# A change to a kernel

A Trainium2 kernel in raw Bass. Each change is traced through the code before it is run; then its result is given, and at the end why.

## The inputs

From the reference program:

~~~python
D_MODEL = 1024
BATCH = 1
SEQ = 256
DEPTH = 1
NORM_EPS = 1e-6
N_BRANCHES = 4
BRANCH_WIDTH = 512
D_FF = 4 * D_MODEL
Q_BLOCK = 128
DN_HEADS = 4
DN_HEAD_DIM = 128
DN_CONV = 4
DN_CHUNK = 64
MLA_HEADS = 4
MLA_Q_RANK = 256
MLA_KV_RANK = 128
MLA_NOPE = 128
MLA_ROPE = 64
MLA_V = 128
MLA_QK_DIM = MLA_NOPE + MLA_ROPE
ROPE_THETA = 10000.0
SG_GROUPS = 4
SG_GROUP_DIM = 128
SG_CHUNK = 128
FOX_HEADS = 4
FOX_HEAD_DIM = 128
IN_SPLITS = (
    3 * DN_HEADS * DN_HEAD_DIM,
    DN_HEADS * DN_HEAD_DIM,
    DN_HEADS,
    DN_HEADS,
    MLA_Q_RANK,
    MLA_KV_RANK,
    MLA_ROPE,
    SG_GROUPS * SG_GROUP_DIM,
    SG_GROUPS * SG_GROUP_DIM,
    3 * FOX_HEADS * FOX_HEAD_DIM,
    FOX_HEADS,
    N_BRANCHES * D_MODEL,
)
D_IN = sum(IN_SPLITS)
DEPTH_2 = 2
PLE_DIM = 256
N_EVEN = (DEPTH_2 + 1) // 2
N_ODD = DEPTH_2 // 2
SSD_HEADS = 16
SSD_HEAD_DIM = 64
SSD_INNER = SSD_HEADS * SSD_HEAD_DIM
SSD_GROUPS = 2
SSD_HPG = SSD_HEADS // SSD_GROUPS
SSD_STATE = 128
def setup_inputs(seed=0):
    out = dict(first_inputs(seed))
    for name, value in second_inputs(seed + 1).items():
        if name != "x":
            out[name + "_2"] = value
    return out
def setup_inputs(seed=0):
    import zlib
    import numpy as np
    out = dict(_drawn_inputs(seed))
    spreads = {}
    factors = {'mla_q_norm_g': 5.233,
     'mla_kv_norm_g': 3.37,
     'mla_qk_q_g': 5.053,
     'mla_qk_k_g': 5.242,
     'fox_q_norm_g': 4.035,
     'fox_k_norm_g': 4.323,
     'ssd_conv_b_2': 8.0,
     'ssd_d_2': 47.886,
     'ssd_norm_w_2': 200.0,
     'b_qkv_2': 8.0,
     'attn_sinks_2': 8.0,
     'b_o_2': 5.099,
     'b_ple_gate_2': 8.0,
     'dn_a_log': 32.6,
     'sg_v_norm_g': 3.476,
     'dn_dt_bias': 8.0,
     'dn_out_norm_g': 3.189}
    for name, (base, spread) in spreads.items():
        noise = np.random.default_rng([zlib.crc32(name.encode()), seed]).standard_normal(out[name].shape)
        drawn = base * np.exp(spread * noise) if base else spread * noise
        out[name] = jnp.asarray(drawn.astype(out[name].dtype))
    for name, factor in factors.items():
        out[name] = (out[name] * factor).astype(out[name].dtype)
    return out
~~~

## The kernel

This version passes the check below. Parts that the changes do not touch are left out, as marked.

~~~python
from contextlib import ExitStack
import numpy as np
import concourse.bass as bass
from concourse import mybir
F32 = mybir.dt.float32
F32R = mybir.dt.float32r
I32 = mybir.dt.int32
ACT = mybir.ActivationFunctionType
ALU = mybir.AluOpType
AX_X = mybir.AxisListType.X
P = 128
TOK = 256
NT = TOK // P
D = 1024
KD = D // P
BANK = 512
NEG = -1.0e30
DN_H = 4
DH = 128
W = 512
MLA_QR, MLA_KVR, NOPE, ROPE = 256, 128, 128, 64
QK = NOPE + ROPE
DFF = 4096
IN_SIZES = (3 * W, W, DN_H, DN_H, MLA_QR, MLA_KVR, ROPE, W, W, 3 * W, DN_H, 4 * D)
(O_DN, O_Z, O_A, O_B, O_CQ, O_CKV, O_KR, O_SU, O_SV, O_FOX, O_FF, O_GATE) = (
    [sum(IN_SIZES[:i]) for i in range(len(IN_SIZES))])
ABC = O_SU - O_A
SSD_H, SSD_D, SSD_N, SSD_G = 16, 64, 128, 2
XBC = SSD_H * SSD_D + 2 * SSD_G * SSD_N
DFF2 = ((8 * D + 3 * 256 - 1) // (3 * 256)) * 256
KF2 = DFF2 // P
PLE = 256
AH, AKV, AD = 16, 4, 64
M_XBC, M_DT, M_B = D, D + XBC, D + XBC + SSD_H
M_C, M_H = M_B + D, M_B + 2 * D
ALPHA = 4 ** 0.25
ZA, ZB = 336, 344
UK = 2
RAW = 5
SPLIT = 6
APART = 4
AHEAD = SPLIT - 1
PARTIAL = ("aq0a", "aka", "mo0a", "mo1a", "ao0a", "ao1a", "ao0b", "ao1b")
CONTINUED = ("aq0", "ak", "mo0b", "mo1b", "ao0b", "ao1b", "ao0c", "ao1c")
def pieces(c0, width):
    if width == ABC + DN_H:
        return (c0, ABC), (O_FF, DN_H)
    if width == SSD_H + ZA:
        return (c0, SSD_H), (0, ZA)
    return ((c0, width),)
def gemm_plan():
# ... lines 52 to 60 left out
    def gates(i):
        for c in range(2):
            g.append((f"gate{i}_{c}", "w_in", KD, O_GATE + i * D + c * W, W, "T"))
    def branch(i):
        for c in range(2):
            g.append((f"br{i}_{c}", f"w_branch{i}", 4, c * W, W, "T"))
# ... lines 67 to 81 left out
    for c in range(3):
        if c == 2:
            g.append(("dt", "w_in_mix", KD, M_DT, SSD_H + ZA, "T"))
        g.append((f"xbc{c}", "w_in_mix", KD, M_XBC + c * W, W, "F"))
    for c in range(2):
# ... lines 87 to 122 left out
TURNS = (("x1", KD), ("oa", 4), ("cqkv", 3), ("merged", KD), ("x2", KD), ("x3", KD), ("p0", 2), ("y", KD),
         ("x4", KD), ("x5", KD), ("x6", KD), ("p1", 2), ("x7", KD), ("x8", KD))
HALVES = 4
def turn_plan():
    plan, at = {}, 0
    for name, nf in TURNS:
        n = -(-nf // 2)
        plan[name] = (at, n, nf)
        at += n
    return plan
CONST = {}
def const_table():
    i = np.arange(P)
    same = (i[:, None] // 64) == (i[None, :] // 64)
    parts = {
# ... lines 138 to 142 left out
        "tri64": (i[:, None] <= i[None, :]) & same,
        "blk64": same, "tri": i[:, None] <= i[None, :], "ones": np.ones((P, P)),
        "strict": i[:, None] < i[None, :],
        "causal0": np.where(i[None, :] <= i[:, None], 0.0, NEG),
# ... lines 147 to 163 left out
CONST_ARRAY = const_table()
HEAD_COLS = CONST["ident"][0] + P
ROWS_A = (("norm1_g", 8), ("mla_q_norm_g", 2), ("mla_kv_norm_g", 1), ("fox_q_norm_g", 1), ("fox_k_norm_g", 1),
          ("dn_conv_w", 48), ("norm2_g", 8), ("sg_v_norm_g", 4))
ROWS_B = (("ssd_conv_w", 48), ("ssd_conv_b", 12), ("sc_conv_w", 24), ("ssd_norm_w", 8), ("b_qk", 10))
HEADS = (("dn_dt_bias", 4), ("dn_a_log", 4), ("fox_f_bias", 4), ("ssd_dt_bias", 16), ("ssd_a_log", 16),
         ("ssd_d", 16), ("attn_sinks", 16))
def starts(table):
    out, at = {}, 0
    for n, k in table:
        out[n] = at
        at += k
    return out, at
def build(nc, a, out):
# ... lines 178 to 182 left out
    C = CONST
    ctx = ExitStack()
    with ctx:
        def sb(name, shape, dt=F32, where=None):
            return (where or ctx).enter_context(nc.sbuf_tensor(name, shape, dt))
        def sem(name):
            return ctx.enter_context(nc.semaphore(name))
# ... lines 190 to 192 left out
        X = sb("X", [P, NT, D])
# ... lines 194 to 211 left out
        def con(name):
            at, n = C[name]
            return ct[:, at:at + n]
        ident = con("ident")
        ones = con("ones")
        eps6, eps5 = con("eps6"), con("eps5")
        def span(first, last):
            return ct[:, C[first][0]:C[last][0] + C[last][1]]
        def headv(name):
            at = head_at[name]
            return heads[:, at:at + dict(HEADS)[name]]
        def acol(name, j=0):
            return colA[:, rows_a[name] + j:rows_a[name] + j + 1]
        def bcol(name, j=0):
            return colB[:, rows_b[name] + j:rows_b[name] + j + 1]
# ... lines 227 to 306 left out
        m3a.close()
        still = sb("still", [P, W], mybir.dt.bfloat16)
        lnr = sb("lnr", [P, 5, D])
        pin = sb("pin", [P, NT, PLE])
# ... lines 311 to 358 left out
        acc = ctx.enter_context(nc.psum_tensor("acc", [P, 2, NT, BANK], F32))
        pm = ctx.enter_context(nc.psum_tensor("pm", [P, 4, BANK], F32))
        names = """p0_in f_rows x_in x1_in id_in r_in eye c_in k_in w_hi w_lo w_used evac0 evac1 t_pe t_hi t_lo rstd xn cols dn_sq
            still dn_l2 dn_rn dn_qkn sp_in sp_e dn_g dn_gc dn_gcs dn_gex dn_rows dn_e0 dn_egr dn_e dn_kk dn_lt dn_kv
            dn_vb dn_y1 dn_ml dn_xn dn_zg dn_t1 dn_t1c dn_pq dn_y dn_uw dn_uws sc_ws sc_vn sc_su sc_s dn_osq dn_oss dn_orn dn_o
            m_cn m_cn2 m_in m_sqs m_ss m_rn m_ang m_cs m_rope m_tn m_tnc m_tr m_trc a_sc a_s a_e a_p a_pt a_ptc
# ... lines 365 to 368 left out
        S = {n: sem(n) for n in names}
        s_raw = [sem(f"s_raw{i}") for i in range(RAW)]
        evac = (S["evac0"], S["evac1"])
        def evac_at(name):
            return evac[chunks[name][0] % 2], chunks[name][6]
# ... lines 374 to 377 left out
        def landed(name):
            return chunks[name][2]
        def begun(name, n):
            return chunks[name][1] + n
        def branch_tiles(i):
            at = 4 * (0, 0, 1, 1)[i]
            return slice(at, at + 4)
        def accT(name):
            n, _, _, _, w, _, _ = chunks[name]
            return acc[:, n % 2, :, 0:w]
        def accF(name):
            n, _, _, _, w, _, _ = chunks[name]
            return acc[:, n % 2].rearrange("p b (f t) -> p (b f) t", t=TOK)[:, 0:w // P, :]
        GATES = (0, 2, 1, 3)
        def row_bank(hb):
            return (0, 1, 3)[hb % 3]
        def scores(st):
            return pm[:, 2 * (st % 2):2 * (st % 2) + 2, 0:3 * P]
        def scores_sinks(st):
            return pm[:, 2 * (st % 2):2 * (st % 2) + 2, 0:3 * P + 2]
        def heads_tiles(br, st):
            at = branch_tiles((1, 3)[st // 2]).start + 2 * (st % 2)
            return br[:, at:at + 2, :].rearrange("p a b -> p (a b)")
        def score_side(st, i):
            at = 3 * P + 8 * i
            return pm[:, 2 * (st % 2), at:at + 4].rearrange("p (h j) -> p h j", h=2)
        FILLED = [begun("aq1", 1), begun("aq1", 2), begun("ao0a", 0), begun("ao1a", 0), begun("ao0b", 0),
                  begun("ao1b", 0), begun("ao0c", 0), begun("ao0c", 1)]
        def diag(j):
            return slice(64 * j, 64 * j + 64)
        def own(first, j):
            return pm[diag(j), first:first + 2, :].rearrange("p a (k s) -> p (a k) s", s=P)[:, :, diag(j)]
        def by_tile(ap):
            return ap.rearrange("p (k s) -> p k s", s=64)
        def level_end(s):
            return begun("fv", s + 2) if s < 3 else begun("sv", s - 2)
# ... lines 414 to 436 left out
        def _(pool):
            nc.gpsimd.memset(still[:], 1.0).then_inc(S["still"], 1)
            for u, (w, k, nk, c0, width) in enumerate(units):
                pool.wait_ge(S["w_hi"], u + 1)
                nc.gpsimd.tensor_tensor(wlo[:, u % SPLIT, 0:nk, 0:width], raw[:, u % RAW, 0:nk, 0:width],
                                        whi[:, u % SPLIT, 0:nk, 0:width].bitcast(F32),
                                        ALU.subtract).then_inc(S["w_lo"], 1)
        @block.scalar
        def _(act):
            seq = [0]
            def link(ins):
                seq[0] += 1
                ins.then_inc(S["act_seq"], 1)
                act.wait_ge(S["act_seq"], seq[0])
            def fn(out_, in_, func, **k):
                return nc.scalar.activation(out_, in_, func, **k)
            def logs():
                nc.scalar.preload_act_table_set("natural_log_exp_and_others")
            split = [0]
            def high_halves(until):
                while split[0] < min(until, len(units)):
                    u = split[0]
                    w, k, nk, c0, width = units[u]
                    act.wait_ge(s_raw[u % RAW], 16 * arrived[u])
                    if u >= SPLIT:
                        act.wait_ge(S["w_used"], u - SPLIT + 1)
                    fn(whi[:, u % SPLIT, 0:nk, 0:width], raw[:, u % RAW, 0:nk, 0:width],
                       ACT.Copy).then_inc(S["w_hi"], 1)
                    split[0] += 1
            def ready(name):
                high_halves(landed(name) + AHEAD)
                act.wait_ge(S["w_used"], landed(name))
            def leave(name, out_, func=ACT.Copy):
                ready(name)
                view = accF(name) if chunks[name][5] == "F" else accT(name)
                fn(out_, view, func).then_inc(evac_at(name)[0], 1)
            def turn(name, hi, gain=None, first=0, stop=None):
                g0, n, nf = turns[name]
                for g in range(first, n if stop is None else stop):
                    k = min(2, nf - 2 * g)
                    act.wait_ge(S["t_pe"], g0 + g + 1)
                    bank = pm[:, (g0 + g) % 4, 0:k * TOK].rearrange("p (f t) -> p f t", t=TOK)
                    if gain is None:
                        fn(hi[:, 2 * g:2 * g + k, :], bank, ACT.Copy).then_inc(S["t_hi"], 1)
                    else:
                        for f in range(k):
                            last = fn(hi[:, 2 * g + f, :], bank[:, f, :], ACT.Copy, scale=gain(2 * g + f))
                        last.then_inc(S["t_hi"], 1)
            def turn_tile(name, hi, t):
                g0 = turns[name][0]
                for h in range(2):
                    g = g0 + 2 * t + h
                    act.wait_ge(S["t_pe"], g + 1)
                    bank = pm[:, g % 4, :].rearrange("p (f t) -> p f t", t=P)
                    fn(hi[:, 4 * h:4 * h + 4, t * P:(t + 1) * P], bank, ACT.Copy).then_inc(S["t_hi"], 1)
            def rstd(out_, in_, n, eps, k=1):
                link(fn(out_, in_, ACT.Ln, scale=1.0 / n, bias=eps))
                return fn(out_, out_, ACT.Exp, scale=-0.5)
# ... lines 495 to 519 left out
            def silu(j):
                act.wait_ge(*evac_at(("dq", "dk", "dv")[j]))
                return fn(qkv[:, 4 * j:4 * j + 4, :], qkv[:, 4 * j:4 * j + 4, :], ACT.Silu)
# ... lines 523 to 605 left out
            def gate(i, c):
                if i != GATES[0]:
                    act.wait_ge(*evac_at(f"br{GATES[GATES.index(i) - 1]}_{c}"))
                leave(f"gate{i}_{c}", gt[:, c], ACT.Sigmoid)
# ... lines 610 to 624 left out
            def squared(i):
                act.wait_ge(*evac_at(("uq1", "ukv1")[i]))
                act.wait_ge(S["m_cn2"], 1 + i)
                fn(msq[:].rearrange("p (t h d) -> p t h d", t=NT, h=4), mq[:, i], ACT.Square).then_inc(S["m_sqs"], 1)
# ... lines 629 to 661 left out
            def exponentials1(st):
                neg, total = attn_neg2[:, st % 2], attn_sum2[:, st % 2]
                act.wait_ge(S["a_s"], st + 1)
                for j in range(2):
                    sc = scores(st)[:, j]
                    fn(sc[:, 0:P], sc[:, 0:P], ACT.Exp, bias=neg[:, j, 0:1], accum_out=total[:, j, 0:1])
                    last = fn(sc[:, P:3 * P], sc[:, P:3 * P], ACT.Exp, bias=neg[:, j, 1:2],
                              accum_out=total[:, j, 1:2])
                last.then_inc(S["a_e"], 1)
            def probabilities1(st):
                act.wait_ge(S["a_pt"], st + 1)
                fn(pT[:, st % 2], scores(st), ACT.Copy).then_inc(S["a_ptc"], 1)
            def outputs1(st):
                act.wait_ge(S["a_o"], st + 1)
                fn(heads_tiles(BRhi, st), pm[:, 2 * (st % 2), :], ACT.Copy).then_inc(S["a_hi"], 1)
# ... lines 677 to 729 left out
            def silu2(j):
                act.wait_ge(*evac_at(f"xbc{j}"))
                fn(xbcT[:, 4 * j:4 * j + 4, :], xbcT[:, 4 * j:4 * j + 4, :], ACT.Silu).then_inc(S["silu2"], 1)
# ... lines 733 to 735 left out
            silu2(1)
            high_halves(landed("dt") + AHEAD)
            logs()
            fn(ea2[:], headv("ssd_a_log"), ACT.Exp)
# ... lines 740 to 742 left out
            act.wait_ge(S["dt_done"], 1)
            fn(zz[:, :, 0:ZA], accT("dt")[:, :, SSD_H:], ACT.Silu).then_inc(evac_at("dt")[0], 1)
            high_halves(landed("xbc2") + AHEAD)
            silu2(2)
# ... lines 747 to 755 left out
            def squares(b):
                act.wait_ge(S["b_yd"], b + 1)
                t, cols = b // 2, slice((b % 2) * W, (b % 2 + 1) * W)
                return fn((xe, hst)[t][:, cols], yd[:, t, cols], ACT.Square, accum_out=ss[:, b:b + 1])
# ... lines 760 to 780 left out
            def load_rows(i):
                for j, n in enumerate(("ln_mix_g", "ln_mix_b", "ln_ffn_g", "ln_ffn_b", "b_ple_gate")):
                    act.dma_start(lnr[:, j, :], a[f"{n}{i}"].partition_broadcast(P)).then_inc(S["ln_in"], 16)
# ... lines 784 to 787 left out
            def layer_norm(n, t):
                act.wait_ge(S["ln_sum"], 2 * n + t + 1)
                rstd(rs[:, t:t + 1], moments[:, t, 1:2], 1, eps5).then_inc(S["ln_rs"], 1)
# ... lines 791 to 819 left out
                def sigmoid(part, view):
                    act.wait_ge(S["g_x"], 2 * i + part + 1)
                    fn(view, view, ACT.Sigmoid).then_inc(S["g_s"], 1)
# ... lines 823 to 839 left out
            def queries(c):
                ready(f"aq{c}")
                for f in range(4):
                    last = fn(aqT[:, 4 * c + f, :], accF(f"aq{c}")[:, f, :], ACT.Identity,
                              bias=bcol("b_qk", 4 * c + f))
                last.then_inc(evac_at(f"aq{c}")[0], 1)
# ... lines 846 to 848 left out
            def key_copy(kv):
                here, there = 64 * (kv % 2), 64 * (1 - kv % 2)
                return fn(akd[there:there + 64, kv, :], akr[here:here + 64, kv // 2, :], ACT.Copy)
# ... lines 852 to 859 left out
            def exponentials(st):
                neg, total = attn_neg2[:, st % 2], attn_sum2[:, st % 2]
                act.wait_ge(S["a_s"], st + 5)
                for j in range(2):
                    one, two = scores_sinks(st)[:, j, 0:P + 1], scores_sinks(st)[:, j, P + 1:3 * P + 2]
                    fn(one, one, ACT.Exp, bias=neg[:, j, 0:1], accum_out=total[:, j, 0:1])
                    last = fn(two, two, ACT.Exp, bias=neg[:, j, 1:2], accum_out=total[:, j, 1:2])
                last.then_inc(S["a_e"], 1)
            def probabilities(st):
                act.wait_ge(S["a_pt"], st + 5)
                fn(wPT2[:, st % 2], scores(st), ACT.Copy).then_inc(S["a_ptc"], 1)
# ... lines 871 to 883 left out
        def _(v):
            seq = [0]
            V = nc.vector
            def link(ins):
                seq[0] += 1
                ins.then_inc(S["dve_seq"], 1)
                v.wait_ge(S["dve_seq"], seq[0])
# ... lines 891 to 905 left out
            def turn_half(name, hi, lo, t, h):
                g = turns[name][0] + 2 * t + h
                v.wait_ge(S["t_hi"], g + 1)
                bank = pm[:, g % 4, :].rearrange("p (f t) -> p f t", t=P)
                part = slice(4 * h, 4 * h + 4), slice(t * P, (t + 1) * P)
                V.tensor_tensor(lo[:, part[0], part[1]], bank, hi[:, part[0], part[1]].bitcast(F32),
                                ALU.subtract).then_inc(S["t_lo"], 1)
            def scratch(bank, n, at=0):
                return pm[:, bank, at:at + n]
            def variance(out_, sums, n, eps):
                return V.tensor_scalar(out_, sums, 1.0 / n, eps, ALU.mult, ALU.add)
            def refine(out_, r, x, y):
                link(V.tensor_tensor(y, x, r, ALU.mult))
                link(V.scalar_tensor_tensor(out=y, in0=y, scalar=-0.5, in1=r, op0=ALU.mult, op1=ALU.mult))
                return V.scalar_tensor_tensor(out=out_, in0=y, scalar=1.5, in1=r, op0=ALU.add, op1=ALU.mult)
            def refine_columns(first, n):
                cols = [slice(c, c + 1) for c in range(first, first + n)]
                for c in cols:
                    last = V.tensor_scalar(rw[:, c], rv[:, c], rs[:, c], rs[:, c], ALU.mult, ALU.mult)
                link(last)
                for c in cols:
                    last = V.tensor_scalar(rw[:, c], rw[:, c], -0.5, 1.5, ALU.mult, ALU.add)
                link(last)
                for c in cols:
                    last = V.tensor_scalar(rs[:, c], rw[:, c], rs[:, c], None, ALU.mult)
                link(last)
# ... lines 932 to 948 left out
            def heads_of(col, n=P):
                return col.rearrange("p t h -> p h t").unsqueeze(3).to_broadcast([P, 4, NT, n])
            def ht(ap):
                return ap.rearrange("p (h t s) -> p h t s", h=4, t=NT)
# ... lines 953 to 1061 left out
            def level_mask(s):
                V.tensor_tensor(by_tile(d_mls[s % 2]), by_tile(d_lt),
                                con(f"lvl{s}").unsqueeze(1).to_broadcast([P, 8, 64]), ALU.mult).then_inc(S["dn_ml"], 1)
# ... lines 1065 to 1146 left out
            def merge(i, c):
                v.wait_ge(S["w_used"], landed(f"br{i}_{c}"))
                v.wait_ge(*evac_at(f"gate{i}_{c}"))
                dst = merged[:, :, c * W:(c + 1) * W]
                done = evac_at(f"br{i}_{c}")
                if i == GATES[0]:
                    V.tensor_tensor(dst, accT(f"br{i}_{c}"), gt[:, c], ALU.mult).then_inc(done[0], 1)
                else:
                    link(V.tensor_tensor(accT(f"br{i}_{c}"), accT(f"br{i}_{c}"), gt[:, c], ALU.mult))
                    V.tensor_tensor(dst, accT(f"br{i}_{c}"), dst, ALU.add).then_inc(done[0], 1)
# ... lines 1157 to 1215 left out
            def masked1(st):
                sc, neg = scores(st), attn_neg2[:, st % 2, 0:2]
                scale, add = (QK ** -0.5, causal) if st < 2 else (DH ** -0.5, fD[:, 2 * st - 4:2 * st - 2])
                v.wait_ge(S["a_sc"], st + 1)
                link(V.scalar_tensor_tensor(out=sc, in0=sc, scalar=scale, in1=add, op0=ALU.mult, op1=ALU.add))
                V.tensor_reduce(neg[:, :, 0:1], sc[:, :, 0:P], AX_X, ALU.max, negate=True)
                V.tensor_reduce(neg[:, :, 1:2], sc[:, :, P:3 * P], AX_X, ALU.max, negate=True).then_inc(S["a_s"], 1)
            def weighted1(st):
                sc, total, inv = scores(st), attn_sum2[:, st % 2, 0:2], attn_inv2[:, st % 2, 0:2]
                v.wait_ge(S["a_e"], st + 1)
                link(V.reciprocal(inv, total))
                V.tensor_tensor(pS[:, st % 2, :, 0:P], sc[:, :, 0:P], inv[:, :, 0:1].to_broadcast([P, 2, P]), ALU.mult)
                V.tensor_tensor(pS[:, st % 2, :, P:3 * P], sc[:, :, P:3 * P],
                                inv[:, :, 1:2].to_broadcast([P, 2, 2 * P]), ALU.mult).then_inc(S["a_p"], 1)
            def output_low1(st):
                v.wait_ge(S["a_hi"], st + 1)
                V.tensor_tensor(heads_tiles(BRlo, st), pm[:, 2 * (st % 2), :], heads_tiles(BRhi, st).bitcast(F32),
                                ALU.subtract).then_inc(S["a_lo"], 1)
# ... lines 1234 to 1253 left out
            def added(name, c):
                v.wait_ge(S["w_used"], landed(name))
                x = X[:, :, c * W:(c + 1) * W]
                V.tensor_tensor(x, accT(name), x, ALU.add).then_inc(evac_at(name)[0], 1)
# ... lines 1258 to 1282 left out
            def per_head(col):
                return col.unsqueeze(col.ndim).to_broadcast(list(col.shape) + [SSD_D])
            def by_head(ap):
                return ap.rearrange("p (h d) -> p h d", d=SSD_D)
            for j in range(3):
# ... lines 1288 to 1299 left out
                if j == 1:
                    turn("p0", PThi, PTlo)
                    v.wait_ge(S["w_used"], landed("dt"))
                    gd = accT("dt")[:, :, 0:SSD_H]
                    link(V.tensor_tensor(gd, gd, headv("ssd_dt_bias").unsqueeze(1).to_broadcast([P, NT, SSD_H]),
                                         ALU.add))
# ... lines 1306 to 1314 left out
                    softplus = softplus_tail(logit[:], sp_y[:], SSD_H,
                                             acc[:, chunks["dt"][0] % 2, 0, SSD_H + ZA:BANK], 0, 32)
                    V.tensor_copy(dtv[:], softplus)
                    V.scalar_tensor_tensor(out=da[:], in0=softplus, scalar=-1.0,
# ... lines 1319 to 1357 left out
            def short_output(c):
                v.wait_ge(S["w_used"], landed(f"sb{c}"))
                v.wait_ge(*evac_at(f"sh{c}"))
                V.tensor_tensor(accF(f"sb{c}"), accF(f"sb{c}"), scv[:], ALU.mult).then_inc(S["c_out"], 1)
                v.wait_ge(S["c_hi"], c + 1)
                V.tensor_tensor(BYlo[:, 8 + 4 * c:12 + 4 * c, :], accF(f"sb{c}"),
                                BYhi[:, 8 + 4 * c:12 + 4 * c, :].bitcast(F32), ALU.subtract)\
                    .then_inc(evac_at(f"sb{c}")[0], 1)
                v.wait_ge(*evac_at(f"sb{c}"))
                V.engine_nop().then_inc(S["c_lo"], 1)
            def decays(hb):
                c, first = hb // 4, 8 * (hb // 2 % 2) + 4 * (hb % 2)
                v.wait_ge(S["b_row"], hb + 1)
                for r in range(4):
                    row = pm[:, row_bank(hb), r * P:(r + 1) * P]
                    last = V.scalar_tensor_tensor(out=row, in0=row, scalar=acs[:, c, first + r:first + r + 1],
                                                  in1=con("strict"), op0=ALU.subtract, op1=ALU.mult)
                last.then_inc(S["b_e0"], 1)
            def products(hb):
                v.wait_ge(S["b_e"], hb + 1)
                if hb >= 4:
                    v.wait_ge(S["b_y"], hb - 3)
                V.scalar_tensor_tensor(out=em[:, hb % 4], in0=pm[:, row_bank(hb), :].rearrange("p (r s) -> p r s", s=P),
                                       scalar=1.0, in1=cbm[:, hb // 2, :].unsqueeze(1).to_broadcast([P, 4, P]),
                                       op0=ALU.min, op1=ALU.mult).then_inc(S["b_m"], 1)
            def finished(b):
                y = yd[:, b // 2, (b % 2) * W:(b % 2 + 1) * W]
                v.wait_ge(S["b_y"], 2 * b + 2)
                link(V.tensor_tensor(pm[:, 2, :], pm[:, 2, :], y, ALU.add))
                v.wait_ge(*evac_at("dt"))
                for c in range(2):
                    v.wait_ge(*evac_at(f"mz{c}"))
                V.tensor_tensor(y, pm[:, 2, :], zz[:, b // 2, (b % 2) * W:(b % 2 + 1) * W], ALU.mult)\
                    .then_inc(S["b_yd"], 1)
# ... lines 1392 to 1411 left out
            def staged(turned, t, c):
                return pm[:, (turns[turned][0] + 2 * t + c) % 4, :]
            def residual(n, name, turned, c, t):
                x = staged(turned, t, c)
                last = V.scalar_tensor_tensor(out=x, in0=X[:, t, c * W:(c + 1) * W], scalar=1.0 if n == 2 else ALPHA,
                                              in1=accT(name)[:, t], op0=ALU.mult, op1=ALU.add)
                return last
            def summed(n, turned, t):
                link(V.bn_stats(stats[:, t, 1, :], staged(turned, t, 1)))
                V.bn_aggr(moments[:, t, :], stats[:, t].rearrange("p c s -> p (c s)")).then_inc(S["ln_sum"], 1)
            def centred(n, at, turned, t, c):
                x = staged(turned, t, c)
                return V.scalar_tensor_tensor(out=x, in0=x, scalar=moments[:, t, 0:1],
                                              in1=lnr[:, at, c * W:(c + 1) * W], op0=ALU.subtract, op1=ALU.mult)
            def scaled(at, turned, t, c):
                cols = slice(c * W, (c + 1) * W)
                V.scalar_tensor_tensor(out=X[:, t, cols], in0=staged(turned, t, c), scalar=rs[:, t:t + 1],
                                       in1=lnr[:, at + 1, cols], op0=ALU.mult, op1=ALU.add).then_inc(S["xh"], 1)
            def first_half(n, at, turned, t):
                v.wait_ge(S["ln_sum"], 2 * n + t + 1)
                link(variance(rv[:, t:t + 1], moments[:, t, 1:2], 1, 1e-5))
                v.wait_ge(S["ln_in"], 16 * 5 * (n // 2 + 1))
                link(centred(n, at, turned, t, 0))
                v.wait_ge(S["ln_rs"], 2 * n + t + 1)
                refine_columns(t, 1)
                scaled(at, turned, t, 0)
# ... lines 1438 to 1475 left out
            def feed_forward(i):
# ... lines 1477 to 1490 left out
                layer_norm(2 * i + 1, 2, (f"fd{i}_0", f"fd{i}_1"), ("x5", "x8")[i])
                def gate(part, c, t, whole=True):
                    cols = slice(c * W, (c + 1) * W)
                    name = f"pg{i}_{c}"
# ... lines 1495 to 1523 left out
            def masked(st):
                sc, neg = scores_sinks(st), attn_neg2[:, st % 2, 0:2]
                v.wait_ge(S["a_sc"], st + 5)
                V.tensor_copy(sc[:, :, 0:3 * P + 2:3 * P + 1],
                              headv("attn_sinks")[:, 2 * st:2 * st + 2].unsqueeze(2).to_broadcast([P, 2, 2]))
                link(V.scalar_tensor_tensor(out=sc[:, :, 1:3 * P + 1], in0=sc[:, :, 1:3 * P + 1], scalar=AD ** -0.5,
                                            in1=wmask, op0=ALU.mult, op1=ALU.add))
                V.tensor_reduce(neg[:, :, 0:1], sc[:, :, 0:P + 1], AX_X, ALU.max, negate=True)
                V.tensor_reduce(neg[:, :, 1:2], sc[:, :, P + 1:3 * P + 2], AX_X, ALU.max,
                                negate=True).then_inc(S["a_s"], 1)
            def weighted(st):
                sc, total, inv = scores_sinks(st), attn_sum2[:, st % 2, 0:2], attn_inv2[:, st % 2, 0:2]
                v.wait_ge(S["a_e"], st + 5)
                link(V.reciprocal(inv, total))
                V.tensor_tensor(wS2[:, st % 2, :, 0:P], sc[:, :, 1:P + 1], inv[:, :, 0:1].to_broadcast([P, 2, P]),
                                ALU.mult)
                V.tensor_tensor(wS2[:, st % 2, :, P:3 * P], sc[:, :, P + 1:3 * P + 1],
                                inv[:, :, 1:2].to_broadcast([P, 2, 2 * P]), ALU.mult).then_inc(S["a_p"], 1)
            def output_low(st):
                v.wait_ge(S["a_o"], st + 5)
                link(V.tensor_copy(AThi[:, st, :], pm[:, 2 * (st % 2), 0:TOK]))
                V.tensor_tensor(ATlo[:, st, :], pm[:, 2 * (st % 2), 0:TOK], AThi[:, st, :].bitcast(F32),
                                ALU.subtract).then_inc(S["a_lo"], 1)
# ... lines 1547 to 1566 left out
        def _(pe):
            T = nc.tensor
            def turn(name, src, first=0, stop=None):
                g0, n, nf = turns[name]
                for g in range(first, n if stop is None else stop):
                    if g0 + g >= 4:
                        pe.wait_ge(S["t_lo"], g0 + g - 3)
                    for f in range(min(2, nf - 2 * g)):
                        for t in range(NT):
                            k = 2 * g + f
                            last = T.transpose(pm[:, (g0 + g) % 4, f * TOK + t * P:f * TOK + (t + 1) * P],
                                               src[:, t, k * P:(k + 1) * P], ident)
                    last.then_inc(S["t_pe"], 1)
            def turn_half(name, n, t, h):
                g = turns[name][0] + 2 * t + h
                pe.wait_ge(S["xh"], 4 * n + 2 * t + h + 1)
                for f in range(4):
                    k = 4 * h + f
                    last = T.transpose(pm[:, g % 4, f * P:(f + 1) * P], X[:, t, k * P:(k + 1) * P], ident)
                last.then_inc(S["t_pe"], 1)
            def turn_tile(name, n, t):
                turn_half(name, n, t, 0)
                turn_half(name, n, t, 1)
            def turned(name):
                return lambda j: (S["t_lo"], turns[name][0] + j + 1)
            def enter(name):
                n, _, _, _, _, _, left = chunks[name]
                before = left - 1 if name not in PARTIAL else left
                if before and name not in CONTINUED:
                    pe.wait_ge(evac[n % 2], before)
            def unit_T(name, u, hi, lo, t):
                n, first, _, kt, width, _, _ = chunks[name]
                s, tok = u % SPLIT, slice(t * P, (t + 1) * P)
                o = acc[:, n % 2, t, 0:width]
                for i in range(units[u][2]):
                    k = UK * (u - first) + i
                    wh, wl = whi[:, s, i, 0:width], wlo[:, s, i, 0:width]
                    T.matmul(o, hi[:, k, tok], wh, start=k == 0 and name not in CONTINUED, stop=False)
                    T.matmul(o, hi[:, k, tok], wl, start=False, stop=False)
                    last = T.matmul(o, lo[:, k, tok], wh, start=False, stop=k == kt - 1 and name not in PARTIAL)
                return last
# ... lines 1608 to 1624 left out
            def product(name, hi, lo, start=0, stop=None, ready=None):
# ... lines 1626 to 1629 left out
                for u in range(first + start, end if stop is None else first + stop):
# ... lines 1631 to 1634 left out
                    for i in range(units[u][2]):
# ... lines 1636 to 1645 left out
                        else:
                            for f in range(width // P):
                                o = acc[:, n % 2, f // 2, (f % 2) * TOK:(f % 2 + 1) * TOK]
                                fs = slice(f * P, (f + 1) * P)
                                T.matmul(o, wh[:, fs], hi[:, k, :], start=opens and f % 2 == 0, stop=False,
                                         skip_group_check=True)
                                T.matmul(o, wh[:, fs], lo[:, k, :], start=False, stop=False, skip_group_check=True)
                                last = T.matmul(o, wl[:, fs], hi[:, k, :], start=False, stop=done,
                                                skip_group_check=True)
                    last.then_inc(S["w_used"], 1)
            def mm(o, lhs, rhs, start=True, stop=True, **k):
                return T.matmul(o, lhs, rhs, start=start, stop=stop, **k)
            def flat(i, n=P):
                return pm[:, i // BANK, i % BANK:i % BANK + n]
            def keep_busy(count):
                for _ in range(count):
                    T.matmul(acc[:, 1, 0, :], still[:, 0:P], still[:], start=True, stop=True)
            pe.wait_ge(S["still"], 1)
            keep_busy(28)
            pe.wait_ge(S["id_in"], 16)
# ... lines 1666 to 1673 left out
            for k in range(KD):
                for t in range(NT):
                    last = T.matmul(pm[:, k // 2, (k % 2) * TOK + t * P:(k % 2) * TOK + (t + 1) * P],
                                    X[:, t, k * P:(k + 1) * P], scale[:, t, :], start=True, stop=True)
                if k % 2:
                    last.then_inc(S["t_pe"], 1)
# ... lines 1680 to 1687 left out
            def from_x(name, start=0, stop=None):
                product(name, XThi, XTlo, start, stop)
            pe.wait_ge(S["dn_sq"], 1)
            for i in range(4):
                last = mm(pm[:, i, :], ones, d_sq[:, i * BANK:(i + 1) * BANK])
            last.then_inc(S["dn_l2"], 1)
            from_x("z")
# ... lines 1695 to 1699 left out
            mm(pm[:, 0, 16:20], con("tri"), nlf[:, 0, :])
            mm(pm[:, 0, 20:24], ones, nlf[:, 0, :], stop=False)
            mm(pm[:, 0, 20:24], con("tri"), nlf[:, 1, :], start=False).then_inc(S["dn_gc"], 1)
            from_x("fq", 0, 2)
# ... lines 1704 to 1733 left out
            def blocks(hf, bank, lhs, rhs):
                for k in range(4):
                    for j in range(2):
                        at = slice(hf * TOK + 64 * k, hf * TOK + 64 * k + 64)
                        moving = ident[diag(j), diag(j)] if rhs is None else rhs[diag(j), at]
                        last = mm(pm[diag(j), 2 * hf + bank, 64 * k:64 * k + 64], lhs[diag(j), at], moving)
                return last
# ... lines 1741 to 1769 left out
            for n in range(4):
                t, r = n // 2, 64 * (n % 2)
                rows = slice(r, r + 64)
                def tile(h):
                    return (h * NT + t) * P
                o_bank = pm[rows, 1 + t, :]
                if n:
# ... lines 1777 to 1782 left out
                    for h in range(4):
                        mm(o_bank[:, h * P:(h + 1) * P], qT[:, tile(h) + r:tile(h) + r + 64],
                           d_s[:, h * P:(h + 1) * P], start=h == 0, stop=False, skip_group_check=True)
                pe.wait_ge(S["sc_vn"], n + 1)
                for h in range(4):
                    i = tile(h)
                    last = mm(o_bank[:, h * P:(h + 1) * P], d_at[rows, i // 2:i // 2 + 64], d_vn[rows, i:i + P],
                              start=n == 0 and h == 0, stop=True, skip_group_check=True)
                    if n < 3:
                        last = mm(pm[:, 3, h * P:(h + 1) * P], d_kdec[rows, i:i + P], d_vn[rows, i:i + P])
# ... lines 1793 to 1800 left out
            def half(name, hi, lo, u, i):
# ... lines 1802 to 1808 left out
                if mode == "F":
                    for f in range(width // P):
                        o = acc[:, n % 2, f // 2, (f % 2) * TOK:(f % 2 + 1) * TOK]
                        fs = slice(f * P, (f + 1) * P)
                        T.matmul(o, wh[:, fs], hi[:, k, :], start=k == 0 and f % 2 == 0, stop=False,
                                 skip_group_check=True)
                        T.matmul(o, wh[:, fs], lo[:, k, :], start=False, stop=False, skip_group_check=True)
                        last = T.matmul(o, wl[:, fs], hi[:, k, :], start=False, stop=k == kt - 1,
                                        skip_group_check=True)
                else:
                    for t in range(NT):
# ... lines 1820 to 1826 left out
            def from_branch(name, start=0, stop=None, ready=None):
                tiles = branch_tiles(int(name[2]))
                product(name, BRhi[:, tiles], BRlo[:, tiles], start, stop, ready=ready)
# ... lines 1830 to 1845 left out
            def transposed1(st):
                pe.wait_ge(S["a_p"], st + 1)
                for j in range(2):
                    for k in range(3):
                        last = T.transpose(scores(st)[:, j, k * P:(k + 1) * P],
                                           pS[:, st % 2, j, k * P:(k + 1) * P], ident)
                last.then_inc(S["a_pt"], 1)
            def mixed1(st):
                pe.wait_ge(S["a_ptc"], st + 1)
                for j in range(2):
                    h = 2 * (st % 2) + j
                    values = [mv[:, t, h * P:(h + 1) * P] if st < 2 else
                              fx[:, t, 2 * W + h * P:2 * W + (h + 1) * P] for t in range(NT)]
                    o, pt = pm[:, 2 * (st % 2), j * TOK:(j + 1) * TOK], pT[:, st % 2, j]
                    mm(o, values[0], pt[:, 0:2 * P], stop=False)
                    last = mm(o[:, P:TOK], values[1], pt[:, 2 * P:3 * P], start=False)
                last.then_inc(S["a_o"], 1)
# ... lines 1863 to 1870 left out
            for h in range(4):
                row = pm[:, 2 + h // 2, (h % 2) * TOK:(h % 2 + 1) * TOK]
                mm(row, nlf[:, 0, h:h + 1].to_broadcast([P, P]), span("tri", "ones"), stop=False)
                last = mm(row[:, P:TOK], nlf[:, 1, h:h + 1].to_broadcast([P, P]), con("tri"), start=False)
            last.then_inc(S["f_rows"], 1)
# ... lines 1876 to 1956 left out
                product(f"f1_{c}", XThi, XTlo)
            product("f2_0", FFhi, FFlo, ready=lambda j: (S["f1_lo"], j // 2 + 1))
            units_f2 = DFF // P // UK
            product("f2_1", FFhi, FFlo, 0, units_f2 - 1)
            pe.wait_ge(*evac_at("f2_0"))
            turn("x3", X, stop=2)
            product("f2_1", FFhi, FFlo, units_f2 - 1)
            product("xbc0", XThi, XTlo, 0, 1, ready=turned("x3"))
            pe.wait_ge(*evac_at("f2_1"))
            turn("x3", X, first=2)
            product("xbc0", XThi, XTlo, 1, ready=turned("x3"))
            product("xbc1", XThi, XTlo)
            pe.wait_ge(S["p_in"], 16)
            turn("p0", pin)
            product("dt", XThi, XTlo)
            product("xbc2", XThi, XTlo, 0, 1)
            pe.wait_ge(S["silu2"], 2)
            pe.wait_ge(*turned("p0")(0))
            for t in range(NT):
                for f in range(8):
                    last = T.transpose(flat(t * D + f * P), xbcT[:, f, t * P:(t + 1) * P], ident)
            last.then_inc(S["s_xs"], 1)
            product("xbc2", XThi, XTlo, 1, 4)
            from_x("mz0")
            from_x("mz1", 0, 1)
            pe.wait_ge(S["s_xd"], 2)
            pe.wait_ge(S["silu2"], 3)
            for c in range(2):
                for g in range(2):
                    k = 2 * c + g
                    last = mm(pm[:, 2, k * P:(k + 1) * P], xbcT[:, 8 + g, c * P:(c + 1) * P],
                              xbcT[:, 10 + g, c * P:(c + 1) * P])
            last.then_inc(S["s_cb"], 1)
            for g in range(2):
                last = T.transpose(pm[:, 3, g * P:(g + 1) * P], xbcT[:, 8 + g, 0:P], ident)
            last.then_inc(S["s_bt"], 1)
            for c in range(2):
                mm(pm[:, 3, 2 * P + c * SSD_H:2 * P + (c + 1) * SSD_H], con("tri"), da[:, c, :])
            mm(pm[:, 3, 2 * P + 2 * SSD_H:2 * P + 3 * SSD_H], ones, da[:, 0, :]).then_inc(S["s_ac"], 1)
            from_x("mz1", 1, 3)
            pe.wait_ge(S["s_btc"], 1)
            pe.wait_ge(S["s_xe"], 1)
            for g in range(2):
                last = mm(pm[:, 2 + g, :], bmt[:, g * P:(g + 1) * P], xe[:, g * W:(g + 1) * W])
            last.then_inc(S["s_st"], 1)
            from_x("mz1", 3, 4)
            pe.wait_ge(S["s_stc"], 1)
            for g in range(2):
                last = mm(pm[:, 2 + g, :], xbcT[:, 10 + g, P:2 * P], hst[:, g * W:(g + 1) * W])
            last.then_inc(S["s_yo"], 1)
            def rows(hb):
                c, first = hb // 4, 8 * (hb // 2 % 2) + 4 * (hb % 2)
                if hb >= 3:
                    pe.wait_ge(S["b_m"], hb - 2)
                elif hb == 2:
                    pe.wait_ge(S["s_yod"], 1)
                for r in range(4):
                    last = mm(pm[:, row_bank(hb), r * P:(r + 1) * P],
                              da[:, c, first + r:first + r + 1].to_broadcast([P, P]), con("tri"))
                last.then_inc(S["b_row"], 1)
            def heads_out(hb):
                b, half = hb // 2, hb % 2
                pe.wait_ge(S["b_m"], hb + 1)
                if b and not half:
                    pe.wait_ge(S["b_yd"], b)
                for r in range(4):
                    at = (4 * half + r) * SSD_D
                    x = (b % 2) * W + at
                    last = mm(pm[:, 2, at:at + SSD_D], em[:, hb % 4, r, :], xdt[:, b // 2, x:x + SSD_D])
                last.then_inc(S["b_y"], 1)
            rows(0)
            rows(1)
            from_x("sc0", 0, 1)
            rows(2)
            for hb in range(8):
                if hb % 4:
                    part = 2 + hb - 1 - hb // 4
                    half("sc0", XThi, XTlo, part // 2, part % 2)
                heads_out(hb)
                if hb < 5:
                    rows(hb + 3)
            from_x("sh0")
            from_x("sb0")
            from_x("sc1")
            from_x("sh1")
            from_x("sb1")
            for c in range(2):
                product(f"mo{c}a", BYhi[:, KD:], BYlo[:, KD:], ready=lambda j: (S["c_lo"], j // 2 + 1))
            pe.wait_ge(S["y_n"], 1)
            turn("y", yd)
            product("mo0b", BYhi[:, 0:KD], BYlo[:, 0:KD], ready=turned("y"))
            tiles_apart("mo1b", BYhi[:, 0:KD], BYlo[:, 0:KD], True)
            def feed_forward(i):
                a_turn, b_turn = (("x4", "x5"), ("x7", "x8"))[i]
                def p_turned(t, j):
                    return turned(("p0", "p1")[i])(0)
                tiles_apart(f"pw{i}_0", PThi, PTlo, False, {(1, 0): lambda: turn_tile(a_turn, 2 * i, 0)}, 1, p_turned)
                tiles_apart(f"pw{i}_1", PThi, PTlo, False, {(1, 0): lambda: turn_half(a_turn, 2 * i, 1, 0)}, 1, p_turned)
                turn_half(a_turn, 2 * i, 1, 1)
                n = -(-DFF2 // W)
                for c in range(n):
                    product(f"fg{i}_{c}", XThi, XTlo, ready=None if c else lambda j: turned(a_turn)(1 + 2 * (j // 2)))
                    product(f"fu{i}_{c}", XThi, XTlo)
                product(f"fd{i}_0", Hhi, Hlo, ready=lambda j: (S["h_lo"], n * i + j // 2 + 1))
                product(f"fd{i}_1", Hhi, Hlo, 0, KF2 // UK - APART)
                tiles_apart(f"fd{i}_1", Hhi, Hlo, True)
                turn_tile(b_turn, 2 * i + 1, 0)
                tiles_apart(f"pg{i}_0", XThi, XTlo, False, {(0, 3): lambda: turn_half(b_turn, 2 * i + 1, 1, 0), (1, 1): lambda: turn_half(b_turn, 2 * i + 1, 1, 1)},
                            ready=lambda t, j: turned(b_turn)(2 * t + j // 2))
            feed_forward(0)
            product("pg0_1", XThi, XTlo, 0, 3)
            pe.wait_ge(S["x_end"], 1)
            turn("x6", X, stop=2)
            product("pg0_1", XThi, XTlo, 3)
            product("aq0a", XThi[:, 0:4], XTlo[:, 0:4], ready=turned("x6"))
            product("aka", XThi[:, 0:4], XTlo[:, 0:4], 0, 1)
            pe.wait_ge(S["x_end"], 2)
            turn("x6", X, first=2)
            product("aka", XThi[:, 0:4], XTlo[:, 0:4], 1)
            product("aq0", XThi[:, 4:8], XTlo[:, 4:8], ready=lambda j: turned("x6")(2 + j))
            pe.wait_ge(S["p_in"], 32)
            turn("p1", pin)
            product("ak", XThi[:, 4:8], XTlo[:, 4:8])
            def score(st):
                if st >= 2:
                    pe.wait_ge(S["a_lo"], st + 3)
                if st == 2:
                    pe.wait_ge(S["a_kd"], 2)
                if st == 4:
                    pe.wait_ge(*evac_at("aq1"))
                kv = st // 2
                for j in range(2):
                    r = slice(64 * j, 64 * j + 64)
                    keys = akr[r, kv // 2, :] if kv % 2 == j else akd[r, kv, :]
                    mm(scores_sinks(st)[:, j, 1:P + 1], aqT[r, st, 0:P], keys[:, 0:P])
                    last = mm(scores_sinks(st)[:, j, P + 1:3 * P + 1], aqT[r, st, P:TOK], keys)
                last.then_inc(S["a_sc"], 1)
            def transposed(st):
                pe.wait_ge(S["a_p"], st + 5)
                for h in range(2):
                    for j in range(3):
                        last = T.transpose(scores(st)[:, h, j * P:(j + 1) * P],
                                           wS2[:, st % 2, h, j * P:(j + 1) * P], ident)
                last.then_inc(S["a_pt"], 1)
            def mixed(st):
                kv = st // 2
                pe.wait_ge(S["a_ptc"], st + 5)
                if st == 0:
                    pe.wait_ge(*evac_at("av"))
                for j in range(2):
                    o = pm[64 * j:64 * j + 64, 2 * (st % 2), 0:TOK]
                    pt = wPT2[:, st % 2, j]
                    mm(o, av[:, 0, kv * AD:(kv + 1) * AD], pt[:, 0:2 * P], stop=False)
                    last = mm(o[:, P:TOK], av[:, 1, kv * AD:(kv + 1) * AD], pt[:, 2 * P:3 * P], start=False)
                last.then_inc(S["a_o"], 1)
            def query(k):
                half("aq1", XThi, XTlo, k // 2, k % 2)
            def out_tile(name, at, i):
                half(name, AThi[:, at:at + 2], ATlo[:, at:at + 2], 0, i)
            def between(st):
                if st == 0:
                    query(2)
                elif st == 1:
                    query(4)
                elif st == 2:
                    query(6)
                    query(7)
                elif st == 3:
                    out_tile("ao1a", 0, 0)
                elif st == 4:
                    out_tile("ao0b", 2, 0)
                elif st == 5:
                    out_tile("ao1b", 2, 0)
                else:
                    half("ao0c", AThi[:, 4:8], ATlo[:, 4:8], 0, st - 6)
            def after(st):
                if st == 0:
                    query(3)
                elif st == 1:
                    query(5)
                elif st == 2:
                    pe.wait_ge(S["a_lo"], 6)
                    out_tile("ao0a", 0, 0)
                    out_tile("ao0a", 0, 1)
                elif st == 3:
                    out_tile("ao1a", 0, 1)
                elif st == 4:
                    out_tile("ao0b", 2, 1)
                elif st == 5:
                    out_tile("ao1b", 2, 1)
            product("av", XThi, XTlo, 0, 2)
            pe.wait_ge(*turned("p1")(0))
            pe.wait_ge(*evac_at("aq0"))
            pe.wait_ge(S["a_kd"], 1)
            score(0)
            score(1)
            product("av", XThi, XTlo, 2, 4)
            query(0)
            query(1)
            for st in range(8):
                transposed(st)
                between(st)
                mixed(st)
                after(st)
                if st < 6:
                    score(st + 2)
            pe.wait_ge(S["a_lo"], 12)
            product("ao0c", AThi[:, 4:8], ATlo[:, 4:8], 1)
            tiles_apart("ao1c", AThi[:, 4:8], ATlo[:, 4:8], True, apart=2)
            feed_forward(1)
            tiles_apart("pg1_1", XThi, XTlo, True)
def kernel(**inputs):
    import concourse.bacc as bacc
    from concourse.bass_utils import run_bass_kernel_spmd
    def flat(name, *shape):
        return np.ascontiguousarray(inputs[name]).reshape(shape)
    arrays = {"x": flat("x", TOK, D), "consts": CONST_ARRAY, "w_in": flat("w_in", D, -1)}
    arrays["positions"] = np.ascontiguousarray(flat("positions", NT, P).T)
    for name in ("mla_w_uq", "mla_w_ukv", "w_out", "w_ff1", "w_ff2"):
        arrays[name] = np.ascontiguousarray(inputs[name])[0]
    for i in range(4):
        arrays[f"w_branch{i}"] = np.ascontiguousarray(inputs["w_branch"])[0, i]
    for i in range(2):
        for name, old in (("w_gate", "w_ffn_gate_2"), ("w_up", "w_ffn_up_2"), ("w_down", "w_ffn_down_2"),
                          ("w_ple", "w_ple_2"), ("w_pgate", "w_ple_gate_2")):
            arrays[f"{name}{i}"] = np.ascontiguousarray(inputs[old])[i]
        arrays[f"p{i}"] = np.ascontiguousarray(inputs["p_2"])[i, 0]
    for name, old in (("w_in_mix", "w_in_mix_2"), ("w_out_mix", "w_out_mix_2"), ("w_qkv", "w_qkv_2"),
                      ("w_o", "w_o_2")):
        arrays[name] = np.ascontiguousarray(inputs[old])[0]
    qk_bias = np.ascontiguousarray(flat("b_qkv_2", -1)[0:10 * P]).reshape(10, P)
    arrays["rows_a"] = np.concatenate([flat(name, -1, P) for name, _ in ROWS_A])
    arrays["rows_b"] = np.concatenate([qk_bias if name == "b_qk" else flat(name + "_2", -1, P)
                                       for name, _ in ROWS_B])
    arrays["heads"] = np.concatenate([flat(name if name[0] in "df" else name + "_2", -1) for name, _ in HEADS])
    arrays["b_v"] = np.ascontiguousarray(flat("b_qkv_2", -1)[10 * P:])
    for name in ("dn_out_norm_g", "mla_qk_q_g", "mla_qk_k_g", "sg_b_s"):
        arrays[name] = flat(name, -1)
    arrays["sg_w_s"] = np.ascontiguousarray(inputs["sg_w_s"])[0]
    arrays["b_o"] = flat("b_o_2", -1)
    for i in range(2):
        for name in ("ln_mix_g", "ln_mix_b", "ln_ffn_g", "ln_ffn_b", "b_ple_gate"):
            arrays[f"{name}{i}"] = np.ascontiguousarray(inputs[name + "_2"])[i]
    nc = bacc.Bacc("TRN2", target_bir_lowering=False, num_devices=1, dynamic_dma_scratch_size=1024)
    a = {n: nc.dram_tensor(f"in_{n}", v.shape, mybir.dt.from_np(v.dtype), kind="ExternalInput").ap()
         for n, v in arrays.items()}
    out = nc.dram_tensor("out_x", (TOK, D), F32, kind="ExternalOutput").ap()
    build(nc, a, out)
    r = run_bass_kernel_spmd(nc, [{f"in_{n}": v for n, v in arrays.items()}], core_ids=[0])
    return r.results[0]["out_x"].reshape(1, TOK, D)
~~~

## The check

Each version is built for the chip and then run in the instruction-level simulator with its race detector on. The run must end, and the outputs must be finite and agree with the reference within bounds. A version can fail by a data race, a semaphore race, a deadlock, NaN or inf, wrong values, a read of memory that it has not written, or a refusal by the build. The simulator fills memory that was never written with NaN and refuses most reads of bytes that still belong to an earlier tile.

## Change 1, to the kernel above

~~~diff
--- before.py
+++ after.py
@@ -2154,6 +2154,10 @@
             query(0)
             query(1)
             for st in range(8):
+                if st == 7:
+                    steady = ones.bitcast(mybir.dt.bfloat16)
+                    for _ in range(18):
+                        T.matmul(pm[:, 1, 0:2 * P], steady[:, 0:P], steady, start=True, stop=True)
                 transposed(st)
                 between(st)
                 mixed(st)
~~~

### Trace

1. The diff has one hunk, in the TensorE stream of the last attention. Before `transposed(7)` it adds `steady = ones.bitcast(bfloat16)` and 18 matmuls into `pm[:, 1, 0:2 * P]`, each `start=True, stop=True`. They touch PSUM bank 1 of `pm` and the constant `ones`, with no semaphore wait or increment. No other line changes.

2. Shapes. `con("ones")` is `ct[:, at:at+n]` with n = 128. Its 4-byte words seen as bf16 give [128, 256]. The stationary operand `steady[:, 0:P]` is [128, 128] and the moving one is [128, 256]. The output is [128, 256] fp32, which is 1024 bytes inside a 2048-byte bank. Both operands are bf16, the pairing `keep_busy` uses with `still`. The innermost step is 1, so halving the element size keeps the view contiguous. The declaration of `ct` is not printed. The other bitcasts printed keep the element size, so this width-changing one has no printed twin.

3. Values. fp32 1.0 is 0x3F800000, read as the bf16 pair 0.0 and 1.0. Every product is finite. `start=True` overwrites, so 18 repeats do not grow the sums. `ones` was already read on this queue by `mm(pm[:, 3, ...], ones, da[:, 0, :])`, so it was loaded long before, and no printed line overwrites it.

4. Who holds bank 1 at that point? `scores(st)` is `pm[:, 2 * (st % 2):2 * (st % 2) + 2]`. For st = 0, 2, 4, 6 that is banks 0 and 1; for st = 1, 3, 5, 7 it is banks 2 and 3. Does the write destroy scores still needed? Step 7's live scores are in 2 and 3, so only step 6's can be at risk.

5. Step 6 by hand. `masked(6)` writes bank 1 and raises `a_s` to 11; `exponentials(6)` waits for 11 and raises `a_e`; `weighted(6)` waits for that and raises `a_p` to 11. TensorE's `transposed(6)` waits for `a_p` at 11, then writes banks 0 and 1. `probabilities(6)` reads both banks and raises `a_ptc` to 11. `mixed(6)` contains `pe.wait_ge(S["a_ptc"], st + 5)`, which is 11. The new matmuls follow `mixed(6)` on the same queue, so ScalarE's last bank 1 read has completed, and VectorE's reads completed before it.

6. Could a reader of step 6's output collide? `mixed(6)` writes `pm[64j.., 2 * (st % 2), 0:TOK]`, which is bank 0. `output_low(6)` reads `pm[:, 0, 0:TOK]`, also bank 0. VectorE may run it beside the new matmuls, but the bank differs. Step 7's masked, exponential and weighted work stays in banks 2 and 3.

7. Could a later score have been placed in bank 1 already? `if st < 6: score(st + 2)` issues `score(7)` after step 5, into 2 and 3; there is no `score(8)`. At the earlier even steps the added branch does not run.

8. Turn `p1`. Summing half-counts gives x1 0, oa 4, cqkv 6, merged 8, x2 12, x3 16, p0 20, y 21, x4 25, x5 29, x6 33, p1 37, x7 38. Group 37 uses bank 1. Its readers are finished, since `pe.wait_ge(*turned("p1")(0))` needs `t_lo` at 38 before `score(0)`.

9. Next writer of bank 1. For x7, `staged` gives (38 + 2t + c) % 4: banks 2, 3, 0, 1. VectorE's `residual` at t = 1, c = 1 writes bank 1. It reads `accT` of the final output products, which TensorE issues after the new block. `between(7)` and the `ao0c`/`ao1c` products come later, and their `w_used` increments sit on matmuls. The Trainium skill's tensor engine page says MATMULs start and complete in program order, so such an increment implies the 18 have landed. The wait inside `layer_norm` is left out, but `residual` must follow these sums to read them.

10. Accumulation state. Does a start in bank 1 break an open group? Clearing has_written covers only the bank written. The mixed pairs use bank 0, and the `ao` partial sums live in `acc`. Step 6's scores and transposes in bank 1 are finished. `transposed(7)` writes 2 and 3.

11. Semaphores. No count moves, so every wait keeps its threshold; the block delays step 7 by a finite amount and creates no cycle.

12. Weighing. No fault was found. The riskiest access is the write to bank 1 after step 6; `pe.wait_ge(S["a_ptc"], st + 5)` in `mixed(6)` closes it. What remains is the builder's handling of the narrowing bitcast and VectorE lines not printed. The forecast is a pass, the matmuls serving to keep the array clock warm.

Verdict before the run: it passes the check (chance of passing: 88 in 100).

### Result

The version passed the check. It also gave the right result on a Trainium2 chip.

## Why change 1 passed

A near version read memory that it had not written, or went out of bounds:

~~~text
RuntimeError: Attempt to read data for sbuf tensor still (id: 88) accessed memory that's potentially conflicting with
  - xdt (line 187, 
~~~

From that version to this one:

~~~diff
--- before.py
+++ after.py
@@ -2156,6 +2156,7 @@
             for st in range(8):
                 if st == 7:
-                    for _ in range(9):
-                        T.matmul(pm[:, 1, :], still[:, 0:P], still[:], start=True, stop=True)
+                    steady = ones.bitcast(mybir.dt.bfloat16)
+                    for _ in range(18):
+                        T.matmul(pm[:, 1, 0:2 * P], steady[:, 0:P], steady, start=True, stop=True)
                 transposed(st)
                 between(st)
~~~

The place most likely to break was the SBUF operand of the filler matmuls, with PSUM bank 1 second. The near version reads `still` before `transposed(7)`; it also has 9 matmuls over the whole bank where this one has 18 over half of it, which the message does not concern. Its message says the read of `still` conflicts with `xdt`. So those bytes had been given to another tensor; the allocation of `xdt` is left out, though `m3a.close()` is printed right before the allocation of `still`, so how this came about is only partly shown. The early `keep_busy(28)` most likely ran before `xdt` was written, so the same tensor was safe there; the write of `xdt` is not printed.

`steady = ones.bitcast(mybir.dt.bfloat16)` reads the constant table `ct` instead. `ident`, from the same table, is used by `transposed(7)` and the later turns, and `ones` is read for `s_ac`. Its words become bf16 0.0 and 1.0, all finite.

Bank 1 is free: `pe.wait_ge(S["a_ptc"], st + 5)` in `mixed(6)` waits for 11, so ScalarE's copy of step 6 is done. `mixed(6)` itself writes bank 0, which is all that `output_low(6)` reads; step 7 uses banks 2 and 3. The rule that a matmul's operand may be read only while its bytes are its own comes from the message; that two engines' accesses to one bank and quadrant must not overlap in time comes from the Trainium skill's PSUM page. The chip run agreed.

The trace in hindsight. The forecast was right. Steps 4 to 6 decided the bank and step 3 the operand: `ones` holds finite values and nothing printed overwrites it. One sentence is too wide: step 10's "The mixed pairs use bank 0" holds for even steps only, since `mixed(7)` writes bank 2, which is still not bank 1. The counts recompute: `a_ptc` 11, `p1` at group 37, the `x7` banks 2, 3, 0, 1. The trace cited `still` in step 2 only for its dtype pairing, and did not ask whether its bytes outlive the start of the kernel, the fault the near version met. Step 2 left the declaration of `ct` open, and step 9 rested on the left-out body of `layer_norm`. The pass settles that the builder accepts the narrowing bitcast to 256 columns; the right result on the chip supports both.

To carry over. When filler matmuls are added late in a kernel, check that their SBUF operand still owns its bytes there, not just that it was written once, and that the last reader of their PSUM bank is behind a wait on the same queue.
